# A change to a kernel

A Trainium2 kernel in raw Bass. Each change is traced through the code before it is run; then its result is given, and at the end why.

## The inputs

From the reference program:

~~~python
D_MODEL = 2048
BATCH = 1
SEQ = 256
DEPTH = 1
CHUNK = 64
PLE_DIM = 256
DN_HEADS = 16
DN_HEAD_DIM = 128
DN_WIDTH = DN_HEADS * DN_HEAD_DIM
SHORT_CONV = 4
CONV_CH = D_MODEL
CONV_KERNEL = 31
N_BRANCHES = 2
EPS = 1e-6
IN_SIZES = (3 * DN_WIDTH,
            DN_WIDTH,
            DN_HEADS,
            DN_HEADS,
            2 * CONV_CH,
            CONV_CH,
            N_BRANCHES * D_MODEL)
IN_COLS = sum(IN_SIZES)
DEPTH_2 = 2
N_MEM = 256
N_A_LAYERS = DEPTH_2 // 2
N_B_LAYERS = DEPTH_2 - N_A_LAYERS
HEAD_DIM = 128
MIX_WIDTH = D_MODEL
MEM_HEADS = 4
MEM_WIDTH = MEM_HEADS * HEAD_DIM
BRANCH_WIDTH = MIX_WIDTH - MEM_WIDTH
POOL_WINDOWS = (2, 4, 8, 16)
N_POOL_GROUPS = len(POOL_WINDOWS)
POOL_GROUP = BRANCH_WIDTH // N_POOL_GROUPS
MOBA_HEADS = BRANCH_WIDTH // HEAD_DIM
MOBA_BLOCK = 256
MOBA_TOPK = 3
Q_CHUNK = 64
IN_WIDTH = 2 * BRANCH_WIDTH + 2 * MEM_WIDTH
DEEPNORM_ALPHA = (2 * DEPTH_2) ** 0.25
DEEPNORM_BETA = (8 * DEPTH_2) ** -0.25
LN_EPS = 1e-5
def setup_inputs(seed=0):
    out = dict(first_inputs(seed))
    for name, value in second_inputs(seed + 1).items():
        if name != "x":
            out[name + "_2"] = value
    return out
def setup_inputs(seed=0):
    import zlib
    import numpy as np
    out = dict(_drawn_inputs(seed))
    spreads = {}
    factors = {'b_gate': 8.0,
     'b_dw': 3.751,
     'ln_g': 2.9,
     'ln_b': 8.0,
     'pool_scale_2': 23.804,
     'g_dn_out': 2.844,
     'mem_2': 3.883,
     'w_mem_kv_2': 3.765}
    for name, (base, spread) in spreads.items():
        noise = np.random.default_rng([zlib.crc32(name.encode()), seed]).standard_normal(out[name].shape)
        drawn = base * np.exp(spread * noise) if base else spread * noise
        out[name] = __import__('jax').numpy.asarray(drawn.astype(out[name].dtype))
    for name, factor in factors.items():
        out[name] = (out[name] * factor).astype(out[name].dtype)
    return out
~~~

## The kernel

This version passes the check below. Parts that the changes do not touch are left out, as marked.

~~~python
from contextlib import ExitStack
import numpy as np
import concourse.bass as bass
from concourse import mybir
F32 = mybir.dt.float32
F32R = mybir.dt.float32r
ALU = mybir.AluOpType
ACT = mybir.ActivationFunctionType
AX = mybir.AxisListType
P = 128
D = 2048
S = 256
TT = S // P
KC = D // P
NB = 512
# ... lines 16 to 18 left out
HEADS = 16
# ... lines 20 to 27 left out
COL_A, COL_BA, COL_B = 0, 4 * D, 4 * D + 2 * HEADS
COL_GATE_B = COL_B + 4 * D
# ... lines 30 to 41 left out
BLK_IN1 = BLK_KV + 6
BLK_OUT1 = BLK_IN1 + 8
BLK_END = BLK_OUT1 + 4
IN_ORDER = (0, 1, 2, 6, 3, 4, 5, 7)
CH_GPRE, CH_LNG, CH_LNB, CH_BDW = 0, 16, 32, 48
# ... lines 47 to 53 stand in the diff
GROUP = 4
EX_VB, EX_KEND, EX_ZS, EX_KQ, EX_END = 0, S, S + P, 2 * S + P, 3 * S + P
def shape_constants():
    i = np.arange(P)
    level5 = -1.0 * ((i[:, None] // 64 == i[None, :] // 64) & (i[:, None] // 32 % 2 == 1) & (i[None, :] // 32 % 2 == 0))
    parts = [np.eye(P), i[:, None] <= i[None, :], np.ones((P, P)), level5]
    return np.ascontiguousarray(np.concatenate([np.asarray(x, np.float32) for x in parts], axis=1))
def pool_bands():
    s = np.arange(S)
    out = np.zeros((S, len(POOL_WINDOWS), S), np.float32)
    for g, w in enumerate(POOL_WINDOWS):
# ... lines 65 to 72 left out
def program(nc, t, out, ctx):
    w_in = t["w_in"][0].rearrange("(k p) n -> p k n", p=P)
# ... lines 75 to 79 left out
    tokens = lambda a: a.rearrange("(t p) n -> p t n", p=P)
    gc_rows = nc.dram_tensor("gc_rows", (TT * HEADS, P), F32, kind="Internal").ap()
    gate_a_dram = nc.dram_tensor("gate_a_tanh", (S, D), F32, kind="Internal").ap()
    gate_b_dram = nc.dram_tensor("gate_b_tanh", (S, D), F32, kind="Internal").ap()
# ... lines 84 to 88 left out
    spot = [17 * kib]
    def sb(name, shape, dt=F32):
        h = nc.alloc_sbuf_tensor_at(name, shape, dt, offset=spot[0])
        spot[0] += (4 * int(np.prod(shape[1:])) + 31) // 32 * 32
        assert spot[0] <= nc.sbuf_usable_end
        return h
    def region(size):
        at = spot[0]
# ... lines 97 to 101 left out
    in_hi = sb("in_hi", [P, KC, S], F32R)
    in_lo = sb("in_lo", [P, KC, S], F32R)
# ... lines 104 to 106 left out
    at_b = spot[0]
    ub_hi = sb("ub_hi", [P, KC, S], F32R)
    ub_lo = sb("ub_lo", [P, KC, S], F32R)
    const = sb("const", [P, K_END])
    chan = sb("chan", [P, CH_END])
    head_all = sb("head_all", [P, HEADS, 12])
    half_g = sb("half_g", [P, P])
    small = sb("small", [P, 64])
    x_rms = small[:, 4:4 + TT]
    eps_col = sb("eps_col", [P, 1])
    halfpow = sb("halfpow", [P, 8])
    pool_eps = sb("pool_eps", [P, 12])
    at_g = spot[0]
# ... lines 120 to 127 stand in the diff
    sgl = sb("sgl", [P, 16, 32])
    dt_b = sb("dt_b", [P, HEADS])
    alog_b = sb("alog_b", [P, HEADS])
    gcT = sb("gcT", [TT * HEADS, P])
    baT = sb("baT", [2 * HEADS, S])
    spot[0] = at_b
# ... lines 134 to 139 left out
    spot[0] = at_g
# ... lines 141 to 153 left out
    assert spot[0] <= nc.sbuf_usable_end
    spot[0] = at_a
# ... lines 156 to 162 left out
    assert spot[0] <= at_a + 16 * kib
    spot[0] = at_a + 16 * kib
# ... lines 165 to 170 left out
    assert spot[0] <= at_a + 28 * kib
    spot[0] = at_a + 28 * kib
    kq4 = sb("kq4", [P, GROUP, 2, P])
    assert spot[0] <= at_b
    spot[0] = at_b
# ... lines 176 to 180 left out
    assert spot[0] <= at_b + 32 * kib
    spot[0] = at_g
# ... lines 183 to 185 left out
    spot[0] = at_b
    zb = sb("zb", [P, KC, S])
    ub = sb("ub", [P, KC, S])
    spot[0] = at_a
    mem_hi = sb("mem_hi", [P, KC, S], F32R)
    mem_lo = sb("mem_lo", [P, KC, S], F32R)
    spot[0] = at_a
# ... lines 193 to 196 left out
    spot[0] = at_a
# ... lines 198 to 201 left out
    assert spot[0] <= at_b
    spot[0] = at_a
    ln_b0 = sb("ln_b0", [P, D])
    spot[0] = at_a
    ln_vec_a = sb("ln_vec_a", [P, 2, D])
    spot[0] = at_b
    mo = sb("mo", [P, TT, D])
    xr = sb("xr", [P, TT, D])
    spot[0] = at_g
    mixf = sb("mixf", [P, TT, D])
    spot[0] = at_g
# ... lines 213 to 215 left out
    vec = sb("vec", [P, D])
    spot[0] = at_v
    gat_a = sb("gat_a", [P, 2, TT, NB])
    spot[0] = at_v
    mem_tok = sb("mem_tok", [P, 2, TT, NB])
    spot[0] = at_v
    bands = sb("bands", [P, TT, len(POOL_WINDOWS), S])
    at_s = spot[0]
    spot[0] = at_v
    pool_w_odd = sb("pool_w_odd", [P, 3, PG])
    spot[0] = at_v
    qT1 = sb("qT1", [P, MOBA_HEADS, S])
    mask = sb("mask", [P, 3 * P])
    spot[0] = at_s
# ... lines 230 to 232 left out
    spot[0] = at_s
    gat_b = sb("gat_b", [P, 2, TT, NB])
    spot[0] = at_s
# ... lines 236 to 243 left out
    assert spot[0] <= nc.sbuf_usable_end
    spot[0] = at_s
# ... lines 246 to 251 left out
    spot[0] = at_s + 4096
# ... lines 253 to 257 left out
    assert spot[0] <= nc.sbuf_usable_end
    pool_w = [pool_w_even, pool_w_odd]
    pairs = [nc.alloc_psum_tensor(f"pair{i}", [P, TT, NB], F32) for i in range(2)]
    QA, QB, RA, RB = (nc.alloc_psum_tensor(n, [P, NB], F32) for n in ("QA", "QB", "RA", "RB"))
    ident, triu = const[:, K_ID:K_ID + P], const[:, K_TRI:K_TRI + P]
    ones = const[:, K_ONE:K_ONE + P]
    level5 = const[:, K_LVL5:K_LVL5 + P]
    def both(x):
        return x.unsqueeze(1).broadcast_to([P, TT, P])
    sem = nc.alloc_semaphore
    w_loaded = [sem(f"w_loaded{u}") for u in range(UNITS)]
    hi_ready = [sem(f"hi_ready{u}") for u in range(UNITS)]
# ... lines 270 to 276 stand in the diff
             "z_tanh", "z_gated", "qkv_cols", "conv_filled", "cw_staged", "head_staged", "conv_tanh", "silu_done",
             "qkv_tokens", "tok_ready", "norms_summed", "pool_a", "scal_ready", "tok_scaled", "kq_cols", "kq_ready",
             "decay_diff", "decay_exp", "decay_ready", "kk_done", "ap_ready",
             "ap_stored", "sv_loaded", "sv_copied", "sv_step", "t_stored", "t_loaded", "tt_zeroed", "ap_loaded", "vbk_loaded", "zs_loaded",
             "rule_on_pe", "rule_on_act", "rule_on_dve", "pool_b", "og_ready", "og_cols", "oa_hi_done", "oa_lo_done",
# ... lines 282 to 297 left out
    def reach(eng, which, value):
        if not isinstance(value, int) or value > 0:
            eng.wait_ge(which, value)
    def load_unit(sp, blk, u, src):
        reach(sp, lo_ready[u], UK * blk)
        sp.dma_start(raw[:, u], src).then_inc(w_loaded[u], 16)
    def load_heads(sp, blk, base, h):
        for u in range(UNITS):
            reach(sp, lo_ready[u], UK * blk)
            for g in range(4):
                sp.dma_start(raw[:, u, :, g * P:(g + 1) * P],
                             w_in[:, u * UK:(u + 1) * UK, bass.ds(base + g * D + h * P, P)]).then_inc(w_loaded[u], 16)
# ... lines 310 to 336 left out
    def pe_block(pe, blk, parity, hi, lo, between=None):
        for q in range(KC):
            u = q // UK
            if q == 0:
                reach(pe, psum_free, blk - 1)
            pe.wait_ge(lo_ready[u], UK * blk + q % UK + 1)
            for tile in range(TT):
                o = pairs[parity][:, tile]
                xh, xl = hi[:, q, tile * P:(tile + 1) * P], lo[:, q, tile * P:(tile + 1) * P]
                wh, wl = w_hi[:, u % 2, q % UK], w_lo[:, u % 2, q % UK]
                pe.matmul(o, xh, wh, start=(q == 0), stop=False)
                pe.matmul(o, xh, wl, start=False, stop=False)
                mm = pe.matmul(o, xl, wh, start=False, stop=(q == KC - 1))
                if tile == TT - 1 and q == KC - 1:
                    mm.then_inc(psum_ready, 1)
                elif tile == TT - 1:
                    mm.then_inc(chunk_used, 1)
                if between:
                    between(2 * q + tile)
# ... lines 356 to 363 left out
    EVENLY = tuple(range(1, 2 * KC, 2))
    def dve_block(dve, blk, between=None, pieces_after=EVENLY):
        for hs in range(2 * KC):
            if between:
                between(hs)
            if hs in pieces_after:
                b, p = ahead(blk, pieces_after.index(hs), 1)
                if not isinstance(b, int) or b < BLK_END:
                    lo_piece(dve, b, p)
    def keys_pe(pe, h, hs):
        if hs == 3:
            pe.wait_ge(psum_free, BLK_A + h + 1)
            reach(pe, s["tok_ready"], h)
            for c in range(3):
                bank = QB[:, 0:S] if c == 2 else QA[:, c * S:(c + 1) * S]
                for tile in range(TT):
                    mm = pe.transpose(bank[:, tile * P:(tile + 1) * P], proj[:, tile, c * P:(c + 1) * P], ident)
            mm.then_inc(s["qkv_cols"], 1)
        if hs == 19:
            pe.wait_ge(s["silu_done"], h + 1)
            for tile in range(TT):
                for c in range(3):
                    mm = pe.transpose((QA, QB)[tile][:, c * P:(c + 1) * P], conv[:, c, tile * P:(tile + 1) * P], ident)
            mm.then_inc(s["qkv_tokens"], 1)
    def keys_act(act, h, par, hs):
        if hs == 0:
# ... lines 390 to 392 left out
            act.activation(proj[:, 0], pairs[par][:, 0], ACT.Copy, scale=x_rms[:, 0:1])
            act.activation(proj[:, 1], pairs[par][:, 1], ACT.Copy, scale=x_rms[:, 1:2]).then_inc(psum_free, 1)
        if hs == 1:
            act.wait_ge(psum_free, BLK_A + h + 1)
            act.activation(z_th[:, :, :], proj[:, :, 3 * P:4 * P], ACT.Tanh, scale=0.5).then_inc(s["z_tanh"], 1)
        if hs == 5:
# ... lines 399 to 401 left out
            for c in range(3):
                ins = act.activation(conv[:, c], conv_in[:, c, 0:S], ACT.Copy, scale=cw[:, 0, c:c + 1])
            ins.then_inc(tap_done, 1)
        if hs == 14:
            act.wait_ge(tap_done, SHORT * h + SHORT)
            act.activation(conv_th[:, :, :], conv[:, :, :], ACT.Tanh, scale=0.5).then_inc(s["conv_tanh"], 1)
        if hs == 20:
            act.wait_ge(s["qkv_tokens"], h + 1)
            reach(act, s["tok_scaled"], h)
            act.activation(tok[:, 0].rearrange("p c n -> p (c n)"), QA[:, 0:3 * P], ACT.Copy)
# ... lines 412 to 421 left out
    def keys_pool(pool, h, par):
# ... lines 423 to 427 left out
        taps = chan[:, CH_SHORT:CH_LONG].rearrange("p (k c h) -> p k c h", k=SHORT, c=3)
# ... lines 429 to 442 left out
    def keys_dve(dve, h, par, hs):
# ... lines 444 to 447 left out
        if hs == 4:
            dve.wait_ge(s["qkv_cols"], h + 1)
            dve.tensor_copy(conv_in[:, 0:2, SHORT - 1:SHORT - 1 + S], QA[:, :].rearrange("p (c n) -> p c n", c=2))
            dve.tensor_copy(conv_in[:, 2, SHORT - 1:SHORT - 1 + S], QB[:, 0:S]).then_inc(s["conv_filled"], 1)
        if hs in (7, 10, 13):
# ... lines 453 to 457 left out
        if hs == 12:
            dve.wait_ge(s["z_gated"], h + 1)
            reach(dve, s["ap_stored"], 32 * (h - 1))
            dve.tensor_tensor(ex[:, par, EX_ZS:EX_ZS + S].rearrange("p (t n) -> p t n", t=TT), z2[:, :, :], both(half_g[:, :]),
# ... lines 462 to 466 left out
    def scores_pe(pe, h, par, hs):
        if hs == 6:
            pe.wait_ge(s["tok_scaled"], h + 1)
            reach(pe, s["ap_ready"], h)
            for tile in range(TT):
                for c in range(3):
                    mm = pe.transpose((RA, RB)[tile][:, c * P:(c + 1) * P], scaled[:, tile, c], ident)
# ... lines 474 to 530 left out
    def all_heads_stored(eng):
        eng.wait_ge(s["ap_stored"], 32 * HEADS)
# ... lines 533 to 547 left out
    def solve_dve(dve, n):
        j, last = divmod(n, 2)
        rows, after = j + 1, SUB - 1 - j
        part = RB[:, S:S + rows * after].rearrange("p (r i) -> p r i", r=rows)
# ... lines 552 to 574 left out
    def t_in_sp(sp, g, k):
# ... lines 576 to 578 left out
        for b in range(P // SUB):
            rows = slice(SUB * b, SUB * (b + 1))
# ... lines 581 to 591 left out
    def zs_in(eng, g):
        eng.dma_start(zs4[:, :, :, :].rearrange("p h t n -> p h (t n)"), head_rows(ex_dram, g, EX_ZS, EX_KQ)).then_inc(s["zs_loaded"], 16)
# ... lines 594 to 605 left out
    def rule_pe(pe, g, hs):
# ... lines 607 to 622 left out
        for tile, at in ((0, 7), (1, 17)):
# ... lines 624 to 645 left out
        if hs == 13:
# ... lines 647 to 653 left out
            for h in range(GROUP):
                mm = pe.matmul(four_of(QA)[:, h], qk_of(h, 0), vn[:, h], start=True, stop=True)
# ... lines 656 to 669 left out
    def oa_pe(pe, g, hs):
        if hs == 1:
# ... lines 672 to 674 left out
            for c in range(2):
                for m in range(2):
                    for tile in range(TT):
                        mm = pe.transpose((QA, QB)[c][:, m * S + tile * P:m * S + (tile + 1) * P], o_t[:, tile, 2 * c + m], ident)
                mm.then_inc(s["og_cols"], 1)
    def rule_act(act, g, hs):
        for tile, at in ((0, 8), (1, 18)):
# ... lines 682 to 685 left out
            if hs == at + 2:
                act.wait_ge(*step(f"z_done{tile}", g))
                reach(act, *step(*(("v_done0", g) if tile else ("v_done1", g - 1))))
                act.activation(zneg[64:P].rearrange("p h n -> p (h n)"), RB[64:P, :], ACT.Copy, scale=-1.0).then_inc(s["rule_on_act"], 1)
# ... lines 690 to 693 left out
        if hs == 16:
            act.wait_ge(*step("qs1_done", g))
            reach(act, *step("o_ready1", g - 1))
            for h in range(GROUP):
                ins = act.activation(oq[:, h], four_of(RB)[:, h], ACT.Copy, scale=head_all[:, GROUP * g + h, 7:8])
# ... lines 699 to 703 left out
    def oa_act(act, g, hs):
        if hs == 2:
            if g == 1:
                act.wait_ge(s["ubz_stored"], 16 * KC)
            for c in range(2):
                act.wait_ge(s["og_cols"], 2 * g + c + 1)
                at = GROUP * g + 2 * c
                act.activation(oa_hi[:, at:at + 2].rearrange("p k n -> p (k n)"), (QA, QB)[c][:, :], ACT.Copy).then_inc(s["oa_hi_done"], 1)
# ... lines 712 to 723 left out
    def rule_dve(dve, g, hs):
# ... lines 725 to 734 left out
        for tile, at in ((0, 12), (1, 22)):
# ... lines 736 to 742 left out
        if hs == 14:
            dve.wait_ge(*step("o_done0", g))
            reach(dve, s["og_cols"], 2 * g)
            dve.tensor_copy(o_t[:, 0], four_of(QA)).then_inc(s["rule_on_dve"], 1)
# ... lines 747 to 769 left out
    def oa_dve(dve, g, hs):
        if hs == 3:
            if g == 1:
                dve.wait_ge(s["gate_a_stored"], 16 * KC)
            for c in range(2):
                dve.wait_ge(s["oa_hi_done"], 2 * g + c + 1)
                at = GROUP * g + 2 * c
                dve.tensor_tensor(oa_lo[:, at:at + 2].rearrange("p k n -> p (k n)"), (QA, QB)[c][:, :],
# ... lines 778 to 782 left out
    def group_sp(sp, j):
        reach(sp, s["gate_biased"], j)
        sp.dma_start(bg[:, :], t["b_gate"][0:1, bass.ds(j * P, P)].rearrange("a n -> (a n)").partition_broadcast(P))\
          .then_inc(s["bg_loaded"], 16)
    def group_out_sp(sp, j):
        sp.wait_ge(s["b_tanh"], j + 1)
        sp.dma_start(tokens(gate_a_dram)[:, :, bass.ds(j * P, P)], bth[:, :, 2]).then_inc(s["gate_a_stored"], 16)
    def group_pe(pe, j, par, hs):
        if hs == 5:
            pe.wait_ge(s["glu_ready"], j + 1)
            reach(pe, s["b_cols_taken"], j)
            for n, src in enumerate((glu2, z2b)):
                for tile in range(TT):
                    mm = pe.transpose(QA[:, n * S + tile * P:n * S + (tile + 1) * P], src[:, tile], ident)
            mm.then_inc(s["b_cols"], 1)
    def group_act(act, j, par, hs):
        if hs == 0:
            act.wait_ge(psum_ready, BLK_B + j + 1)
            reach(act, s["glu_ready"], j)
            act.activation(bproj[:, 0], pairs[par][:, 0], ACT.Copy, scale=x_rms[:, 0:1])
            act.activation(bproj[:, 1], pairs[par][:, 1], ACT.Copy, scale=x_rms[:, 1:2]).then_inc(psum_free, 1)
        if hs == 1:
            act.wait_ge(s["gate_biased"], j + 1)
            reach(act, s["gate_a_stored"], 16 * j)
            act.activation(bth[:, :, :, :].rearrange("p t c n -> p t (c n)"), bproj[:, :, P:NB], ACT.Tanh, scale=0.5)\
               .then_inc(s["b_tanh"], 1)
        if hs == 5:
            act.wait_ge(s["b_cols"], j + 1)
            reach(act, s["u_ready"], j - 1)
            act.activation(upad[:, par, LONG - 1:LONG - 1 + S], QA[:, 0:S], ACT.Copy, scale=0.5)
            reach(act, s["ubz_stored"], 16 * (j - 1))
            act.activation(ubz[:, par, 0], QA[:, S:2 * S], ACT.Copy, scale=0.25)\
               .then_inc(s["b_cols_taken"], 1)
        if 8 <= hs < 8 + 2 * POOL_TAPS and hs % 2 == 0:
# ... lines 817 to 822 left out
            act.activation(tap[:, n % 2], upad[:, par, k:k + S], ACT.Copy, scale=cwl[:, k:k + 1])\
               .then_inc(tap_ready[n % 2], 1)
    def group_pool(pool, j, par):
        reach(pool, s["u_summed"], j)
        reach(pool, s["pool_taps"], (POOL_TAPS - 1) * j)
        taps = chan[:, CH_LONG:CH_END].rearrange("p (k g) -> p k g", g=KC)
        pool.tensor_copy(cwl[:, LONG:LONG + 1], chan[:, bass.ds(CH_BDW + j, 1)])
# ... lines 830 to 839 left out
    def group_dve(dve, j, par, hs):
# ... lines 841 to 851 left out
        if 6 <= hs < 6 + DVE_TAPS:
            k = hs - 6
            src, a = upad[:, par, k:k + S], taps_sum[:, (k % 2) * S:(k % 2 + 1) * S]
            if k == 0:
# ... lines 856 to 861 left out
                dve.tensor_scalar(a, src, cwl[:, 0:1], cwl[:, LONG:LONG + 1], ALU.mult, ALU.add).then_inc(long_tap[0], 1)
            elif k == 1:
                dve.tensor_scalar(a, src, cwl[:, 1:2], None, ALU.mult).then_inc(long_tap[1], 1)
            else:
                n = (DVE_TAPS + 1 - k % 2) // 2
                dve.wait_ge(long_tap[k % 2], n * j + k // 2)
                dve.scalar_tensor_tensor(a, src, cwl[:, k:k + 1], a, ALU.mult, ALU.add).then_inc(long_tap[k % 2], 1)
# ... lines 869 to 898 left out
    BANKS = (QA, QB, RA, RB)
    def turn_pe(pe, base, src, first_wait, groups=range(KC // 2)):
        for g in groups:
            first_wait(g)
            reach(pe, s["turned_lo"], base + g - 3)
            for k in (2 * g, 2 * g + 1):
                for tile in range(TT):
                    mm = pe.transpose(BANKS[(base + g) % 4][:, (k % 2) * S + tile * P:(k % 2) * S + (tile + 1) * P],
                                      src(tile, k), ident)
            mm.then_inc(s["turned"], 1)
    def turn_act(act, base, hi, scale=None, factor=1.0, groups=range(KC // 2)):
        for g in groups:
            act.wait_ge(s["turned"], base + g + 1)
            if scale is None:
                ins = act.activation(hi[:, 2 * g:2 * g + 2].rearrange("p k n -> p (k n)"), BANKS[(base + g) % 4][:, :], ACT.Copy, scale=factor)
            else:
                for k in range(2):
                    ins = act.activation(hi[:, 2 * g + k], BANKS[(base + g) % 4][:, k * S:(k + 1) * S], ACT.Copy,
                                         scale=scale[:, 2 * g + k:2 * g + k + 1])
            ins.then_inc(s["turned_hi"], 1)
    def turn_dve(dve, base, hi, lo, scale=None, factor=1.0, groups=range(KC // 2)):
        for g in groups:
            dve.wait_ge(s["turned_hi"], base + g + 1)
            if scale is None:
                ins = dve.scalar_tensor_tensor(lo[:, 2 * g:2 * g + 2].rearrange("p k n -> p (k n)"), BANKS[(base + g) % 4][:, :], factor,
                                               hi[:, 2 * g:2 * g + 2].rearrange("p k n -> p (k n)").bitcast(F32),
                                               ALU.mult, ALU.subtract)
            else:
                for k in range(2):
                    ins = dve.scalar_tensor_tensor(lo[:, 2 * g + k], BANKS[(base + g) % 4][:, k * S:(k + 1) * S],
                                                   scale[:, 2 * g + k:2 * g + k + 1], hi[:, 2 * g + k].bitcast(F32),
# ... lines 930 to 949 stand in the diff
        sp.wait_ge(s["gc_stored"], 16)
        sp.wait_ge(s["head_ready"], 1)
# ... lines 952 to 966 stand in the diff
        for k in range(KC):
            pe.matmul(RA[0:2 * HEADS, 0:S], ba_hi[:, k], in_hi[:, k], start=(k == 0), stop=False)
            pe.matmul(RA[0:2 * HEADS, 0:S], ba_lo[:, k], in_hi[:, k], start=False, stop=False)
            mm = pe.matmul(RA[0:2 * HEADS, 0:S], ba_hi[:, k], in_lo[:, k], start=False, stop=(k == KC - 1))
        mm.then_inc(s["ba_done"], 1)
    def decays_turn_pe(pe):
        pe.wait_ge(s["baT_copied"], 1)
        for tile in range(TT):
            mm = pe.transpose(RB[:, tile * 2 * HEADS:(tile + 1) * 2 * HEADS], baT[:, tile * P:(tile + 1) * P],
                              ident[0:2 * HEADS, 0:2 * HEADS])
        mm.then_inc(s["ba_done"], 1)
    def decays_pe(pe):
        pe.wait_ge(s["sg_g"], 1)
        pe.matmul(QA[:, 0:2 * HEADS], triu, sgl[:, 15], start=True, stop=True)
        pe.matmul(QB[:, 0:2 * HEADS], ones, sgl[:, 15], start=True, stop=True).then_inc(s["gc_done"], 1)
# ... lines 982 to 990 stand in the diff
        act.activation(ba_hi[:, :, :], ba_raw[:, :, :], ACT.Copy).then_inc(s["ba_split"], 1)
        for tile in range(TT):
            reach(act, s["x_ss"], tile)
            act.activation(x_squares[:, :], x_tok[:, tile], ACT.Square, accum_out=small[:, tile:tile + 1])\
               .then_inc(s["x_ss"], 1)
    def decays_act(act):
        v = lambda i: sgl[:, i]
        act.wait_ge(s["ba_out"], 1)
        act.activation(v(2), v(1), ACT.Exp, scale=-1.0).then_inc(s["sg_a"], 1)
        act.wait_ge(s["ba_in"], 80)
        act.activation(v(14)[:, 0:HEADS], alog_b[:, :], ACT.Exp).then_inc(s["sg_a"], 1)
        act.activation(v(13), v(7), ACT.Tanh, scale=0.5).then_inc(s["sg_a"], 1)
        act.wait_ge(s["sg_exp"], 1)
        act.activation(v(5), v(3), ACT.Ln).then_inc(s["sg_a"], 1)
        act.wait_ge(s["gc_copied"], 2)
# ... lines 1006 to 1009 left out
    def start_pool(pool):
# ... lines 1011 to 1014 left out
        pool.memset(conv_in[:, :, 0:SHORT - 1], 0.0).then_inc(s["pads_ready"], 1)
        pool.wait_ge(s["pads_ready"], 1)
        pool.wait_ge(s["x_ss"], TT)
        pool.tensor_scalar(small[:, 2:4], small[:, 0:2], 1.0 / D, EPS, ALU.mult, ALU.add).then_inc(s["x_rms"], 1)
# ... lines 1019 to 1028 stand in the diff
           .then_inc(s["ba_lo_ready"], 1)
    def decays_dve(dve):
        n = [0]
        def then(ins):
            n[0] += 1
# ... lines 1034 to 1040 left out
        dve.wait_ge(s["ba_in"], 80)
        dve.wait_ge(s["x_rms"], 2)
        for tile in range(TT):
            bank = RB[:, tile * 2 * HEADS:(tile + 1) * 2 * HEADS]
            dve.tensor_scalar(w(7)[:, tile], bank[:, 0:HEADS], x_rms[:, tile:tile + 1], None, ALU.mult)
            ins = dve.scalar_tensor_tensor(w(0)[:, tile], bank[:, HEADS:2 * HEADS], x_rms[:, tile:tile + 1], dt_b[:, :],
                                           ALU.mult, ALU.add)
        then(ins)
        dve.tensor_scalar(v(12), v(0), 0.0, None, ALU.max)
        dve.scalar_tensor_tensor(v(1), v(0), -1.0, v(0), ALU.mult, ALU.max).then_inc(s["ba_out"], 1)
        then(dve.tensor_scalar(half_g[:, :], half_g[:, :], 0.5 * float(P) ** 0.5, None, ALU.mult))
# ... lines 1052 to 1054 left out
        then(dve.tensor_scalar(v(4), v(3), -1.0, None, ALU.add))
        then(dve.tensor_scalar(v(6), v(4), 0.0, None, ALU.is_equal))
        then(dve.tensor_tensor(v(8), v(4), v(6), ALU.add))
        then(dve.reciprocal(v(9), v(8)))
        then(dve.tensor_tensor(v(10), v(9), v(2), ALU.mult))
        dve.wait_ge(s["sg_a"], 4)
        then(dve.tensor_tensor(v(11), v(10), v(5), ALU.mult))
        then(dve.tensor_tensor(v(8), v(6), v(2), ALU.mult))
        then(dve.tensor_tensor(v(11), v(11), v(8), ALU.add))
        then(dve.tensor_tensor(v(11), v(11), v(12), ALU.add))
# ... lines 1065 to 1070 left out
        dve.tensor_copy(v(0), QA[:, 0:2 * HEADS]).then_inc(s["gc_copied"], 1)
        dve.wait_ge(s["gc_copied"], 1)
        dve.tensor_copy(hv[:, 2], w(0))
        dve.tensor_tensor(v(1), QB[:, 0:2 * HEADS], v(0), ALU.subtract).then_inc(s["gc_copied"], 1)
        dve.wait_ge(s["gcT_done"], 1)
        dve.tensor_copy(gcT[:, :], QA[0:TT * HEADS, 0:P]).then_inc(s["gc_copied"], 1)
        dve.wait_ge(s["sg_a"], 6)
        dve.tensor_scalar(hv[:, 4], hv[:, 3], -1.0, None, ALU.mult).then_inc(s["head_ready"], 1)
    def ready(eng, blk):
        eng.wait_ge(psum_ready, blk + 1)
        eng.wait_ge(psum_free, blk)
# ... lines 1082 to 1084 left out
    cols = lambda n: slice(n * NB, (n + 1) * NB)
# ... lines 1086 to 1090 left out
    MEM_TURNS = {BLK_Y + 6: (0, 12), BLK_Y + 7: (4, 14)}
    X_TURNS = {BLK_MEM_V0: (0, TURN_X1), BLK_MEM1: (1, TURN_X2)}
    LN0 = 32 * (BLK_Y + 2 - BLK_GB)
    def norm_b_pe(pe, at):
        at -= LN0
        if 2 <= at < 6:
# ... lines 1097 to 1099 left out
            for j in range(4 * c, 4 * c + 4):
                mm = pe.matmul(QA[:, 0:S], ones, ub[:, j], start=(j == 0), stop=(j == KC - 1))
# ... lines 1102 to 1109 left out
    def norm_b_act(act, at):
        at -= LN0
        if at == 6:
            act.wait_ge(s["var_done"], 1)
            act.activation(mub[:, :], QA[:, 0:S], ACT.Copy, scale=1.0 / D).then_inc(s["mean_ready"], 1)
# ... lines 1115 to 1119 left out
        if at == 18:
            act.wait_ge(s["var_done"], 5)
            act.activation(rsb[:, :], QB[:, 0:S], ACT.Sqrt, scale=1.0 / D, bias=eps_col[:, :]).then_inc(s["mean_ready"], 1)
        if at >= 22 and (at - 22) % 8 == 0 and at < 22 + 32:
            c = (at - 22) // 8
            act.wait_ge(s["ln_scaled"], c + 1)
            for j in range(4 * c, 4 * c + 4):
                ins = act.activation(ub[:, j], ub[:, j], ACT.Identity, scale=chan[:, CH_LNG + j:CH_LNG + j + 1],
                                     bias=chan[:, CH_LNB + j:CH_LNB + j + 1])
            ins.then_inc(s["ln_affine"], 1)
        if at >= 24 and (at - 24) % 8 == 0 and at < 24 + 32:
# ... lines 1131 to 1133 left out
            act.activation(sqb[:, c % 2], ub[:, 4 * c:4 * c + 4], ACT.Tanh, scale=0.5).then_inc(s["ln_tanh"], 1)
# ... lines 1135 to 1178 left out
    def attention(at, step):
        for blk, first, n in ATT_AT.values():
            p, hs = divmod(at - 32 * (blk - BLK_GB), PERIOD)
            for second in (True, False):
                if at >= 32 * (blk - BLK_GB) and 0 <= p - second < n:
                    step(first + p - second, hs, second)
# ... lines 1185 to 1188 left out
    def attend_pe(pe, i, hs, second):
        q, k, v, causal, to = ATTEND[i]
        if second and hs == 1:
            pe.wait_ge(s["probs_ready"], i + 1)
            reach(pe, s["probT_ready"], i)
            for tile in range(TT):
                at, keys = score_span(causal, tile)
                for c in range(at, at + keys, P):
                    mm = pe.transpose(RB[:, c:c + P], sc[:, c:c + P], ident)
            mm.then_inc(s["probs_turned"], 1)
        if second and hs == 4:
            pe.wait_ge(s["probT_ready"], i + 1)
            reach(pe, s["att_ready"], i)
            for tile in range(TT):
                at, keys = score_span(causal, tile)
                n = keys // P
                for key in range(n):
                    mm = pe.matmul(QA[:, tile * P:(tile + 1) * P], probT[:, at + key * P:at + (key + 1) * P], v(key),
# ... lines 1207 to 1223 left out
    def attend_act(act, i, hs, second):
        to = ATTEND[i][4]
        mx, sums, inv = st[:, 48:50], st[:, 50:52], st[:, 52:54]
        if second and hs == 4:
            act.wait_ge(s["attended"], i + 1)
            act.wait_ge(s["sums_inverted"], i + 1)
            for tile in range(TT):
                ins = act.activation(mo[:, tile, to:to + P], QA[:, tile * P:(tile + 1) * P], ACT.Copy, scale=inv[:, tile:tile + 1])
# ... lines 1232 to 1275 left out
    def heads_pe(pe, n, stage, hs, blk):
        if hs in (2, 4):
# ... lines 1278 to 1282 left out
            for m in range(2):
                for tile in range(TT):
                    c = (2 * r + m) * P
                    mm = pe.transpose(QB[:, m * S + tile * P:m * S + (tile + 1) * P], stage[:, tile, c:c + P], ident)
# ... lines 1287 to 1296 left out
        if hs in (2, 4):
# ... lines 1298 to 1302 left out
    RMS = {BLK_OUT: (0, 1.0 / D, EPS, 1.0), BLK_PLE: (1, 0.25 / D, EPS, 0.5)}
# ... lines 1304 to 1397 left out
    def pool_pe(pe, blk, hs):
        if blk == POOL_BLK and hs >= 4 and hs % 4 == 0 and hs < 28:
# ... lines 1400 to 1404 left out
            for m in range(2):
                c = 2 * r + m
                for tile in range(TT):
                    first = tile * P
# ... lines 1409 to 1436 left out
    OWN = {BLK_OUT0: (TURN_M0, mo, "mixed_ready", 0, 0.5), BLK_KV: (TURN_H1, xr, "ln_done", 0, 1.0),
           BLK_OUT1: (TURN_M1, mo, "mixed_ready", 4, 0.5)}
    OWN_AT = {0: 1, 3: 2, 7: 3, 11: 4, 15: 5, 19: 6, 23: 7}
    def own_pe(pe, blk, g):
        base, src, what, per, _ = OWN[blk]
        turn_pe(pe, base, whole(src), lambda g: pe.wait_ge(s[what], per + g // 2 + 1), range(g, g + 1))
# ... lines 1443 to 1445 left out
        turn_dve(dve, OWN[blk][0], in_hi, in_lo, factor=OWN[blk][4], groups=range(g, g + 1))
    def beside_pe(pe, blk, hs):
        at = 32 * (blk - BLK_GB) + hs
# ... lines 1449 to 1457 left out
        if blk in Y_TURNS and hs == 4:
            n, base = Y_TURNS[blk]
            turn_pe(pe, base, whole(mixf), lambda g: pe.wait_ge(s["mix_ready"], n + 1), range(2 * n, 2 * n + 2))
        if blk in MEM_TURNS and hs in MEM_AT:
            first, base = MEM_TURNS[blk]
# ... lines 1463 to 1468 left out
        if blk in X_TURNS and hs >= 12 and hs % 2 == 0 and hs < 28:
            g = (hs - 12) // 2
            n, base = X_TURNS[blk]
            turn_pe(pe, base, whole(xr), lambda g: pe.wait_ge(s["x_added"], 4 * n + g // 2 + 1), range(g, g + 1))
# ... lines 1473 to 1520 left out
    def beside_act(act, blk, hs):
        at = 32 * (blk - BLK_GB) + hs
# ... lines 1523 to 1536 left out
        if BLK_GB <= done < BLK_GB + 4 and hs in (4, 9):
            n = done - BLK_GB
            if hs == 4:
                act.wait_ge(psum_free, done + 1)
                act.activation(gst[:, n % 2], gst[:, n % 2], ACT.Tanh, scale=0.5).then_inc(s["gb_tanh"], 1)
            else:
                act.wait_ge(s["gb_tanh"], n + 1)
                reach(act, s["gb_stored"], 16 * n)
                act.dma_start(tokens(gate_b_dram)[:, :, cols(n)], gst[:, n % 2]).then_inc(s["gb_stored"], 16)
# ... lines 1546 to 1551 left out
        if blk in MEM_TURNS and hs in MEM_AT:
            first, base = MEM_TURNS[blk]
# ... lines 1554 to 1583 left out
        if blk == BLK_PLE and hs == 2:
            act.wait_ge(s["e_done"], 1)
            act.activation(pT[:, :, :].rearrange("p k n -> p (k n)"), QA[:, :], ACT.Copy).then_inc(s["pT_ready"], 1)
# ... lines 1587 to 1599 left out
    def ple_act(act, done, hs):
        n = done - BLK_PLE
        if hs == 0:
# ... lines 1603 to 1605 left out
            for tile in range(TT):
                ins = act.activation(stage0[:, tile], pairs[done % 2][:, tile], ACT.Tanh, scale=0.5)
# ... lines 1608 to 1621 left out
    def beside_dve(dve, blk, hs):
        at = 32 * (blk - BLK_GB) + hs
# ... lines 1624 to 1626 left out
        if BLK_GB <= done < BLK_GB + 4 and hs == 0:
# ... lines 1628 to 1632 left out
            for tile in range(TT):
                ins = dve.scalar_tensor_tensor(gst[:, n % 2, tile], pairs[done % 2][:, tile], x_rms[:, tile:tile + 1],
# ... lines 1635 to 1661 left out
        if blk in Y_TURNS and hs == 4:
            n, base = Y_TURNS[blk]
            turn_dve(dve, base, in_hi, in_lo, factor=0.5, groups=range(2 * n, 2 * n + 2))
        if blk in MEM_TURNS and hs in MEM_AT:
            first, base = MEM_TURNS[blk]
            g = first + MEM_AT.index(hs)
            turn_dve(dve, base, mem_hi, mem_lo, groups=range(g, g + 1))
# ... lines 1669 to 1677 left out
        if blk in X_TURNS and hs >= 12 and hs % 2 == 0 and hs < 28:
            g = (hs - 12) // 2
            turn_dve(dve, X_TURNS[blk][1], in_hi, in_lo, groups=range(g, g + 1))
# ... lines 1681 to 1719 left out
    def tail_dve(dve):
        for blk in range(BLK_GB, BLK_END):
            before_dve(dve, blk)
            dve_block(dve, blk, lambda hs: beside_dve(dve, blk, hs))
# ... lines 1724 to 1730 left out
    def tail_pool(pool):
        def load(to, src, done):
            pool.dma_start(to, src).then_inc(s[done], 16)
# ... lines 1734 to 1736 left out
        row_of = lambda a: a.partition_broadcast(P)
        mem = lambda c: load(mem_tok[:, c % 2], tokens(t["mem_2"][0])[:, :, cols(c)], f"mem_loaded{c % 2}")
        gate_a = lambda n: load(gat_a[:, n % 2], tokens(gate_a_dram)[:, :, cols(n)], f"gat_loaded{n % 2}")
        gate_b = lambda n: load(gat_b[:, n % 2], tokens(gate_b_dram)[:, :, cols(n)], f"gat_loaded{n % 2}")
        def reload(to, i, c):
            half = slice(c * KC // 2, (c + 1) * KC // 2)
            pool.dma_start(to[:, half], ubz_dram[half, :, i].rearrange("k p n -> p k n")).then_inc(s["ubz_loaded"], 16)
        load(vec[:, :], row_of(t["b_gate"][0, D:2 * D]), "vec_loaded")
# ... lines 1745 to 1747 left out
        after(gate_a_stored=16 * KC)
# ... lines 1749 to 1758 left out
        after(ubz_loaded=32)
        for c in range(2):
            reload(zb, 0, c)
        after(ub_hi_done=4, ln_gated=4)
        after(gb_stored=64)
# ... lines 1764 to 1775 left out
        load(xr[:, :, :], tokens(t["x"][0]), "vec_loaded")
        after(turned=TURN_MEM + 8)
        load(vec[:, :], row_of(t["g_post"][0]), "vec_loaded")
        rms_pool(pool, 0)
        after(mo_scaled=4)
        load(vec[:, :], row_of(t["g_ple"][0]), "vec_loaded")
        load(p_tok[:, :, :], tokens(t["p"][0, 0]), "vec_loaded")
# ... lines 1783 to 1786 left out
        after(mo_scaled=8)
# ... lines 1788 to 1795 left out
        after(pool_done=POOLED + 4)
# ... lines 1797 to 1799 left out
        after(pool_done=POOLED + 4, ln_gain=4)
        load(mask[:, :], t["causal_mask"], "vec_loaded")
        after(mixed_ready=8, attended=len(ATTEND))
# ... lines 1803 to 1805 left out
    SOURCES = [(w_in, COL_GATE_B + n * NB) for n in range(4)]
# ... lines 1807 to 1812 left out
    assert len(SOURCES) == BLK_END - BLK_GB
    def tail_sp(sp):
        for blk, (w, col) in enumerate(SOURCES, BLK_GB):
# ... lines 1816 to 1832 left out
        for c in range(4):
            sp.wait_ge(s["ln_done"], 4 + c + 1)
            sp.dma_start(tokens(out)[:, :, cols(c)], xr[:, :, cols(c)]).then_inc(s["out_stored"], 16)
# ... lines 1836 to 1838 left out
    def _(sp):
# ... lines 1840 to 1859 left out
            if j == 14:
                solve_out_sp(sp)
            if j == 15:
                t_in_sp(sp, 0, 1)
                t_in_sp(sp, 0, 0)
# ... lines 1865 to 1872 stand in the diff
                turn(eng)
            if hs == (14 if turn else 5):
                then(eng)
        return between
    def beside(parts):
# ... lines 1878 to 1880 left out
        return between
    @block.tensor
    def _(pe):
        keys = lambda h, par, hs: keys_pe(pe, h, hs)
# ... lines 1885 to 1891 stand in the diff
        heads(2, 0)
        heads(2, 1)
        with pe.Fori(4, HEADS, 2) as h:
            for i in range(2):
                heads(h, i)
        pe_block(pe, BLK_B, 0, in_hi, in_lo, beside([(scores, HEADS - 2, 0), (keys, HEADS - 1, 1)]))
        pe_block(pe, BLK_B + 1, 1, in_hi, in_lo, beside([(scores, HEADS - 1, 1), (group, 0, 0)]))
        groups = lambda j, i: pe_block(pe, BLK_B + j + i, i, in_hi, in_lo, beside([(group, j + (i - 1), 1 - i)]))
# ... lines 1900 to 1906 left out
    def _(act):
# ... lines 1908 to 1913 left out
        act_block(act, 0, decays_beside(decays_first_act, decays_act, act))
        act.wait_ge(s["x_rms"], 2)
# ... lines 1916 to 1935 left out
    def _(dve):
        keys = lambda h, par, hs: keys_dve(dve, h, par, hs)
        scores = lambda h, par, hs: scores_dve(dve, h, par, hs)
        group = lambda j, par, hs: group_dve(dve, j, par, hs)
# ... lines 1940 to 1946 stand in the diff
        heads = lambda h, i: dve_block(dve, h + i, beside([(scores, h + (i - 2), i), (keys, h + (i - 1), 1 - i)]))
        heads(2, 0)
        heads(2, 1)
        with dve.Fori(4, HEADS, 2) as h:
            for i in range(2):
                heads(h, i)
        dve_block(dve, BLK_B, beside([(scores, HEADS - 2, 0), (keys, HEADS - 1, 1)]))
        dve_block(dve, BLK_B + 1, beside([(scores, HEADS - 1, 1), (group, 0, 0)]))
# ... lines 1955 to 1957 left out
                if 0 <= n < SOLVE_STEPS:
                    solve_dve(dve, n)
        for j in range(2, KC):
            dve_block(dve, BLK_B + j, beside([(group, j - 1, 1 - j % 2), (solve, BLK_B + j, 0)]))
# ... lines 1962 to 1969 stand in the diff
        with pool.Fori(3, HEADS - 1, 2) as h:
            for i in range(2):
                keys_pool(pool, h + i, 1 - i)
        keys_pool(pool, HEADS - 1, 1)
# ... lines 1974 to 1981 left out
def kernel(**inputs):
# ... lines 1983 to 1985 left out
    inputs = dict(inputs, shape_constants=shape_constants(), pool_bands=pool_bands(), causal_mask=causal_mask())
# ... lines 1987 to 1990 left out
    out = nc.dram_tensor("out_0_dram", (1, S, D), F32, kind="ExternalOutput").ap()
# ... lines 1992 to 1994 left out
~~~

## The check

Each version is built for the chip and then run in the instruction-level simulator with its race detector on. The run must end, and the outputs must be finite and agree with the reference within bounds. A version can fail by a data race, a semaphore race, a deadlock, NaN or inf, wrong values, a read of memory that it has not written, or a refusal by the build. The simulator fills memory that was never written with NaN and refuses most reads of bytes that still belong to an earlier tile.

## Change 1, to the kernel above

~~~diff
--- before.py
+++ after.py
@@ -47,7 +47,7 @@
 CH_SHORT = 64
 CH_LONG = CH_SHORT + SHORT * 3 * HEADS
 CH_END = CH_LONG + LONG * KC
-ROW_TILES = [(CH_GPRE, 64), (CH_SHORT, 96), (CH_SHORT + 96, 96)] + [(CH_LONG + 124 * i, 124) for i in range(4)]
+ROW_TILES = [(CH_GPRE, 16), (CH_LNG, 48), (CH_SHORT, 96), (CH_SHORT + 96, 96)] + [(CH_LONG + 124 * i, 124) for i in range(4)]
 K_ID, K_TRI, K_ONE, K_LVL5 = 0, P, 2 * P, 3 * P
 K_END = 4 * P
 SUB = 32
@@ -120,8 +120,9 @@
     spot[0] = at_a
     x_tok = sb("x_tok", [P, TT, D])
     x_squares = sb("x_squares", [P, D])
+    rows = sb("rows", [P, len(ROW_TILES), P])
+    assert spot[0] <= at_b
     spot[0] = at_b
-    rows = sb("rows", [P, len(ROW_TILES), P])
     ba_raw = sb("ba_raw", [P, KC, 2 * HEADS])
     ba_hi = sb("ba_hi", [P, KC, 2 * HEADS], F32R)
     ba_lo = sb("ba_lo", [P, KC, 2 * HEADS], F32R)
@@ -270,7 +271,7 @@
     lo_ready = [sem(f"lo_ready{u}") for u in range(UNITS)]
     chunk_used = sem("chunk_used")
     psum_ready, psum_free = sem("psum_ready"), sem("psum_free")
-    names = ("rows_in", "x_in", "ba_in", "rows_cols", "chan_ready", "x_ss", "x_rms",
+    names = ("rows_in", "gain_in", "x_in0", "x_in1", "ba_in", "rows_cols", "chan_ready", "x_ss", "x_rms",
              "ba_split", "ba_lo_ready", "ba_done", "baT_copied", "ba_out", "sg_v", "sg_a", "sg_exp", "sg_g", "gc_done", "gc_copied",
              "gcT_done", "gc_stored", "head_ready", "turned", "turned_hi", "turned_lo",
              "pads_ready", "tap_done",
@@ -930,20 +931,23 @@
                                                    ALU.mult, ALU.subtract)
             ins.then_inc(s["turned_lo"], 1)
     def start_sp(sp):
-        sp.dma_start(const[:, K_ID:K_ID + P], t["shape_constants"][:, K_ID:K_ID + P]).then_inc(s["rows_in"], 16)
-        vecs = [t[n].rearrange("a (r c) -> (a r) c", c=P) for n in ("g_pre", "ln_g", "ln_b", "b_dw")]
+        sp.dma_start(const[:, K_ID:K_ID + P], t["shape_constants"][:, K_ID:K_ID + P]).then_inc(s["gain_in"], 16)
+        sp.dma_start(rows[0:KC, 0], t["g_pre"].rearrange("a (r c) -> (a r) c", c=P)).then_inc(s["gain_in"], 16)
+    def small_loads_act(act):
+        act.dma_start(half_g[:, :], t["g_dn_out"][0].partition_broadcast(P)).then_inc(s["ba_in"], 16)
+        act.dma_start(ba_raw[:, :, :], w_in[:, :, COL_BA:COL_BA + 2 * HEADS]).then_inc(s["ba_in"], 16)
+        act.dma_start(const[:, P:], t["shape_constants"][:, P:]).then_inc(s["ba_in"], 16)
+        act.dma_start(dt_b[:, :], t["dt_bias"][0].partition_broadcast(P)).then_inc(s["ba_in"], 16)
+        act.dma_start(alog_b[:, :], t["a_log"][0].partition_broadcast(P)).then_inc(s["ba_in"], 16)
+    def rows_loads_pool(pool):
+        vecs = [t[n].rearrange("a (r c) -> (a r) c", c=P) for n in ("ln_g", "ln_b", "b_dw")]
         for i, v in enumerate(vecs):
-            sp.dma_start(rows[16 * i:16 * (i + 1), 0], v).then_inc(s["rows_in"], 16)
+            pool.dma_start(rows[16 * i:16 * (i + 1), 1], v).then_inc(s["rows_in"], 16)
         short = t["w_conv_qkv"][0].rearrange("k (r c) -> (k r) c", c=P)
         long = t["w_dw"][0].rearrange("k (r c) -> (k r) c", c=P)
-        for i, (at, n) in enumerate(ROW_TILES[1:], 1):
+        for i, (at, n) in enumerate(ROW_TILES[2:], 2):
             src = short[at - CH_SHORT:at - CH_SHORT + n] if at < CH_LONG else long[at - CH_LONG:at - CH_LONG + n]
-            sp.dma_start(rows[0:n, i], src).then_inc(s["rows_in"], 16)
-        sp.dma_start(ba_raw[:, :, :], w_in[:, :, COL_BA:COL_BA + 2 * HEADS]).then_inc(s["ba_in"], 16)
-        sp.dma_start(const[:, P:], t["shape_constants"][:, P:]).then_inc(s["ba_in"], 16)
-        sp.dma_start(dt_b[:, :], t["dt_bias"][0].partition_broadcast(P)).then_inc(s["ba_in"], 16)
-        sp.dma_start(alog_b[:, :], t["a_log"][0].partition_broadcast(P)).then_inc(s["ba_in"], 16)
-        sp.dma_start(half_g[:, :], t["g_dn_out"][0].partition_broadcast(P)).then_inc(s["ba_in"], 16)
+            pool.dma_start(rows[0:n, i], src).then_inc(s["rows_in"], 16)
     def decays_sp(sp):
         sp.wait_ge(s["gc_copied"], 3)
         sp.dma_start(gc_rows, gcT[:, :]).then_inc(s["gc_stored"], 16)
@@ -952,15 +956,23 @@
         sp.wait_ge(s["ba_done"], 2)
         sp.dma_start(gc_b[:, :, :], gc_rows.partition_broadcast(P)).then_inc(s["gc_stored"], 16)
     def start_pe(pe):
-        pe.wait_ge(s["rows_in"], 16 * (4 + len(ROW_TILES)))
-        for i, (at, n) in enumerate(ROW_TILES):
+        pe.wait_ge(s["gain_in"], 32)
+        pe.transpose(QA[:, 0:KC], rows[0:KC, 0], ident[0:KC, 0:KC]).then_inc(s["rows_cols"], 1)
+        def first(g):
+            if g == 0:
+                pe.wait_ge(s["chan_ready"], 1)
+            if g % 4 == 0:
+                pe.wait_ge(s[f"x_in{g // 4}"], 16)
+        turn_pe(pe, 0, lambda tile, k: x_tok[:, tile, k * P:(k + 1) * P], first)
+    def rows_pe(pe, hs):
+        i = hs - ROWS_AT
+        if 0 < i < len(ROW_TILES):
+            at, n = ROW_TILES[i]
+            if i == 1:
+                pe.wait_ge(s["rows_in"], 16 * (len(ROW_TILES) + 1))
+                pe.wait_ge(s["gc_copied"], 3)
             reach(pe, s["chan_ready"], i - 1)
             pe.transpose((QA, QB)[i % 2][:, 0:n], rows[0:n, i], ident[0:n, 0:n]).then_inc(s["rows_cols"], 1)
-        def first(g):
-            if g == 0:
-                pe.wait_ge(s["x_in"], 32)
-                pe.wait_ge(s["chan_ready"], len(ROW_TILES))
-        turn_pe(pe, 0, lambda tile, k: x_tok[:, tile, k * P:(k + 1) * P], first)
     def decays_first_pe(pe):
         pe.wait_ge(s["turned_lo"], KC // 2)
         pe.wait_ge(s["ba_lo_ready"], 1)
@@ -982,9 +994,11 @@
         pe.wait_ge(s["gc_copied"], 1)
         pe.transpose(QA[0:TT * HEADS, 0:P], sgl[:, 0], ident).then_inc(s["gcT_done"], 1)
     def start_act(act):
-        for tile in range(TT):
-            act.dma_start(x_tok[:, tile], tokens(t["x"][0])[:, tile]).then_inc(s["x_in"], 16)
-        act.wait_ge(s["chan_ready"], len(ROW_TILES))
+        for c in range(2):
+            half = slice(c * D // 2, (c + 1) * D // 2)
+            act.dma_start(x_tok[:, :, half], tokens(t["x"][0])[:, :, half]).then_inc(s[f"x_in{c}"], 16)
+        small_loads_act(act)
+        act.wait_ge(s["chan_ready"], 1)
         turn_act(act, 0, in_hi, scale=chan[:, CH_GPRE:CH_GPRE + KC])
     def decays_first_act(act):
         act.wait_ge(s["ba_in"], 80)
@@ -1019,10 +1033,16 @@
         pool.wait_ge(s["x_rms"], 1)
         pool.tensor_tensor(small[:, 4:6], small[:, 2:4], halfpow[:, 0:2], ALU.pow).then_inc(s["x_rms"], 1)
     def start_dve(dve):
-        for i, (at, n) in enumerate(ROW_TILES):
+        dve.wait_ge(s["rows_cols"], 1)
+        dve.tensor_copy(chan[:, 0:KC], QA[:, 0:KC]).then_inc(s["chan_ready"], 1)
+        turn_dve(dve, 0, in_hi, in_lo, scale=chan[:, CH_GPRE:CH_GPRE + KC])
+    ROWS_AT = 19
+    def rows_dve(dve, hs):
+        i = hs - ROWS_AT
+        if 0 < i < len(ROW_TILES):
+            at, n = ROW_TILES[i]
             dve.wait_ge(s["rows_cols"], i + 1)
             dve.tensor_copy(chan[:, at:at + n], (QA, QB)[i % 2][:, 0:n]).then_inc(s["chan_ready"], 1)
-        turn_dve(dve, 0, in_hi, in_lo, scale=chan[:, CH_GPRE:CH_GPRE + KC])
     def decays_first_dve(dve):
         dve.wait_ge(s["ba_split"], 1)
         dve.tensor_tensor(ba_lo[:, :, :], ba_raw[:, :, :], ba_hi[:, :, :].bitcast(F32), ALU.subtract)\
@@ -1865,8 +1885,10 @@
         group_out_sp(sp, KC - 2)
         group_sp(sp, KC - 1)
         tail_sp(sp)
-    def decays_beside(first, then, eng, turn=None):
+    def decays_beside(first, then, eng, turn=None, rows=None):
         def between(hs):
+            if rows:
+                rows(eng, hs)
             if hs == 2:
                 first(eng)
             if hs == 6 and turn:
@@ -1885,7 +1907,7 @@
         scores = lambda h, par, hs: scores_pe(pe, h, par, hs)
         group = lambda j, par, hs: group_pe(pe, j, par, hs)
         start_pe(pe)
-        pe_block(pe, 0, 0, in_hi, in_lo, decays_beside(decays_first_pe, decays_pe, pe, decays_turn_pe))
+        pe_block(pe, 0, 0, in_hi, in_lo, decays_beside(decays_first_pe, decays_pe, pe, decays_turn_pe, rows_pe))
         pe.wait_ge(s["head_ready"], 1)
         pe_block(pe, 1, 1, in_hi, in_lo, beside([(keys, 0, 0)]))
         heads = lambda h, i: pe_block(pe, h + i, i, in_hi, in_lo, beside([(scores, h + (i - 2), i), (keys, h + (i - 1), 1 - i)]))
@@ -1940,7 +1962,7 @@
         start_dve(dve)
         for q in range(AHEAD):
             lo_piece(dve, 0, q)
-        dve_block(dve, 0, decays_beside(decays_first_dve, decays_dve, dve))
+        dve_block(dve, 0, decays_beside(decays_first_dve, decays_dve, dve, rows=rows_dve))
         dve.wait_ge(s["gc_stored"], 32)
         dve.wait_ge(s["pads_ready"], 3)
         dve_block(dve, 1, beside([(keys, 0, 0)]))
@@ -1962,8 +1984,10 @@
         tail_dve(dve)
     @block.gpsimd
     def _(pool):
+        rows_loads_pool(pool)
         start_pool(pool)
         pool.wait_ge(s["head_ready"], 1)
+        pool.wait_ge(s["chan_ready"], len(ROW_TILES))
         b_buffers_pool(pool)
         for h in range(3):
             keys_pool(pool, h, h % 2)
~~~

### Trace

1. The hunks in order.
 - ROW_TILES: 7 entries become 8. (0,64) splits into (0,16) and (16,48).
 - SBUF: `rows` moves from `at_b` to behind `x_squares` at `at_a`, with a new assert. `ba_raw` and the buffers after it slide down.
 - Semaphores: `x_in` becomes `gain_in`, `x_in0` and `x_in1`.
 - Loads: SP keeps identity and `g_pre`. ACT takes x halves and five small loads. Pool takes the other rows.
 - PE: `start_pe` turns only tile 0; `rows_pe` turns tiles 1 to 7 in QA/QB during block 0.
 - DVE: `start_dve` copies tile 0; `rows_dve` copies the rest.
 - `decays_beside` gains `rows`; Pool waits `chan_ready` for 8.

2. Space. `x_tok` is 2·2048·4 = 16384 bytes, `x_squares` 8192, `rows` 8·128·4 = 4096, so the end is `at_a` + 28 KiB. The passing code puts `kq4` (4·2·128·4 = 4096 bytes) at `at_a + 28 * kib` and asserts `<= at_b`, so the new assert holds. Does a later tenant of that range meet `rows` early? Its last reads are PE's transposes in block 0. The printed rule buffers come far later. The tenants in the omitted layout lines cannot be named.

3. Load counts.
 - `gain_in`: two DMAs, 32, and PE waits 32.
 - `ba_in`: five DMAs, 80, and the waits remain 80.
 - `rows_in`: Pool issues 3 vectors plus `ROW_TILES[2:]`, 6 more, total 144; the wait is 16·(8+1) = 144.
 - All waits are for the full total, so partial DMA increments cannot satisfy them early.
 - The three vectors fill rows 0 to 47 of tile 1, matching n = 48 and columns 16 to 63.

4. x halves. Column half 0 is k = 0..7, groups g = 0..3; half 1 is groups 4..7. `if g % 4 == 0` waits `x_in0` at g = 0 and `x_in1` at g = 4. ACT's later Square reads all of `x_tok`; ACT has by then waited `turned` up to 8, after both PE waits. That closes it.

5. Does `turn_dve` read `chan` right after its own write with no wait? DVE first waits `turned_hi` for 1. ACT increments that after `act.wait_ge(s["chan_ready"], 1)`, which is attached to DVE's copy. The Trainium skill warns that same-engine program order is not enough on DVE; here the path through ACT supplies completion. QA as bank of group 0 is likewise guarded by PE's `chan_ready` wait of 1.

6. Entry of `rows_pe`. ROWS_AT = 19, so i = 1..7 run at hs 20..26. At i = 1 PE waits `rows_in` 144 and `gc_copied` 3. The third `gc_copied` increment is on the copy out of QA, the second on the subtract out of QB. Both banks are free on entry.

7. Inside the run.
 - i = 1: QB, no further wait.
 - i = 2: QA, waits `chan_ready` 1.
 - i = 3: QB, waits 2, so tile 1 has left QB.
 - i = 4: QA, waits 3, so tile 2 has left QA.
 - i = 7: QB, waits 6, so tiles 0 to 5 are copied.
 - DVE waits `rows_cols` i+1 each time. PE and DVE stay on opposite banks.

8. Deadlock? PE at hs 19+i needs `chan_ready` i−1, given by DVE at hs 19+i−2 before that trip's lo piece. DVE at hs 19+i needs PE's same trip. DVE at hs 5 already waits for PE at hs 14, which needs pieces 0..7. DVE has made AHEAD + 2 pieces there, so AHEAD is at least 6. At hs 26 PE needs pieces 0..13; DVE has made 13 + AHEAD. No cycle appears in the printed lines.

9. After the run: who protects tile 6 in QA (DVE hs 25) and tile 7 in QB (DVE hs 26)? The next PE writer is `keys_pe` for h = 0 at block 1, hs 3, transposing into `QA` for c = 0, 1 and `QB[:, 0:S]` for c = 2. Formerly every chan copy was finished before `turn_pe` began.

10. The printed waits on that path.
 - `pe.wait_ge(s["head_ready"], 1)`: incremented at the end of `decays_dve`, DVE hs 5, before the row copies.
 - `pe.wait_ge(psum_free, BLK_A + h + 1)`: incremented by ACT's copy out of `pairs`, fed by PE's own `psum_ready`. ACT gets no `rows` callback.
 - `reach(pe, s["tok_ready"], h)`: zero at h = 0, no wait.
 - No `chan_ready` wait above 6 exists on PE; only Pool waits 8, and the printed `keys_pe` waits on nothing from Pool before this write.

11. Can `lo_ready` order it? By hs 3 of block 1 PE has consumed pieces q = 0, 1, overall pieces 16 and 17. DVE makes piece AHEAD + n after hs 2n+1. With AHEAD = 6, piece 17 is n = 11, hs 23; a larger AHEAD puts it earlier. To cover the between call of hs 25 AHEAD would have to be at most 5, and for hs 26 at most 4, against the 6 of step 8. So `lo_ready` does not cover either copy.

12. The hidden route: the three omitted lines opening `keys_act` at hs 0 could hold a wait, and the ACT program has omitted lines after `x_rms`. The printed text gives them no link to `chan_ready`. On time alone, several matmul trips separate hs 26 from block 1 hs 3, so DVE would normally have finished; that is distance, not order. The skill says engines synchronise only through semaphores, and a TensorE write beside a VectorE read of one bank and quadrant is a collision.

13. Remaining places. Pool's `chan_ready` 8 wait precedes its reads of `chan` taps. `const[:, P:]` reaches PE through DVE's `ba_in` 80 and `sg_g`. The slide at `at_b` moves `gcT` and `baT`; `b_buffers_pool` and its tenants are omitted, so that overlap cannot be tested. DMAs from ACT and Pool are legal plain copies.

14. Weighing: counts, banks within the run and progress close. The one opening is the hand-over of QA and QB from the last two row copies to block 1's key transposes, unordered by any printed wait. The forecast is a data race on those PSUM banks, with doubt left by the omitted ACT lines.

Verdict before the run: it fails with a data race (chance of passing: 36 in 100).

### Result

The version failed with a data race.

~~~text
PsumBankConflict: PSUM bank conflict (core 0): PE WRITE(QA) and the earlier DVE READ(QA) both use PSUM bank 4, partitions 0-31, and nothing orders them: the earlier instruction is DVE instruction #68 and engine PE is only synchronized with DVE instructions through #67.
Prior Instruction I-14882 : DVE TensorCopy wait:S[rows_cols]>=7 out=[dt.float32@chan_59_set+504:[[752, 128], [1, 124]]] in=[dt.float32@QA_set:[[512, 128], [1, 124]]]  update:S[chan_ready]++1
Current Instruction I-1501 :  PE Matmult wait:S[psum_free]>=1 out=[dt.float32@QA_set:[[512, 128], [1, 128]]] in=[dt.float32@const_58_set:[[512, 128], [1, 128]], dt.float32@proj_78_set:[[1024, 128], [1, 128]]] start_tensor_calc=True stop_tensor_calc=True is_transpose=True tile_size=(128, 128) tile_position=(0, 0) 
~~~

## Trying a fix

Step 9 found this fault and step 10 its missing wait. `rows_cols` >= 7 and `chan` offset 504 name tile 6 in `QA`, DVE #68; PE knows DVE only through #67. Tile 7 in `QB` is equally open. One wait for all eight copies, before block 1, covers both banks.

~~~diff
--- before.py
+++ after.py
@@ -1910,4 +1910,5 @@
         pe_block(pe, 0, 0, in_hi, in_lo, decays_beside(decays_first_pe, decays_pe, pe, decays_turn_pe, rows_pe))
         pe.wait_ge(s["head_ready"], 1)
+        pe.wait_ge(s["chan_ready"], len(ROW_TILES))
         pe_block(pe, 1, 1, in_hi, in_lo, beside([(keys, 0, 0)]))
         heads = lambda h, i: pe_block(pe, h + i, i, in_hi, in_lo, beside([(scores, h + (i - 2), i), (keys, h + (i - 1), 1 - i)]))
~~~

The eighth `chan_ready` increment sits on the copy of tile 7, which DVE makes after tile 6, so the wait orders both banks before `keys_pe`. It cannot lock: PE has already issued all eight transposes in block 0, and the DVE copies need nothing from PE's block 1. What stays open is a second conflict hidden by the first, likeliest between `rows` in its new place and a tenant in a left-out line. Chance of passing: 86 in 100.

The patched version passed the check.

The run confirms that the added wait closes the hand-over in `QA` and that no second fault shows, `rows` in its new place included; on a chip the patched version was not run. It cures the fault and gives up any overlap of block 1's first matmuls with the last copies. The forecast's "all eight transposes in block 0" is false: tile 0's stands in `start_pe`, so block 0 holds seven.

## Why change 1 failed

The rule, from the Trainium skill's PSUM page, is that a TensorE write and a VectorE read of one bank and quadrant need an order between them.

Before the change, `first` waited `chan_ready` for `len(ROW_TILES)` ahead of the first turn, so no copy into `chan` was still open when PE reached block 1.

On a chip an overlap raises `PSUM_COLLISION` and spoils the read, and a late copy would take the transposed `proj` columns of head 0 as taps. How often timing meets it: not run.

The trace in hindsight. The forecast was right. Steps 9 to 11 decided it, by following the last copies to `keys_pe` and finding no wait on them. The recounts hold: `rows` ends 28672 bytes after `at_a`, `rows_in` totals 144, AHEAD is at least 6, and piece 17 is then made by hs 23, ahead of the hs 25 copy.

Step 12 left open the omitted ACT lines. The message settles that they give PE no order with tile 6's copy. Step 13 could not test the overlap of the moved buffers with `b_buffers_pool`; the patched version moves the same buffers and passes.

The second copy that step 9 named, tile 7 in QB, is unordered too: DVE makes it after #68, and `keys_pe` goes on from `QA` to `QB` with no further wait, though the message does not name it. The patched version's wait covers both.

To carry over. When PSUM copies move from a fully awaited prologue into a block that alternates two banks, check the last copy out of each bank against the next writer of that bank, wherever it stands, since the loop's own lagged wait stops short of them.
